# A change to a kernel

A Trainium2 kernel in raw Bass. Each change is traced through the code before it is run; then its result is given, and at the end why.

## The inputs

From the reference program:

~~~python
D_MODEL = 1024
BATCH = 1
SEQ = 256
DEPTH = 2
MIX_WIDTH = D_MODEL
DN_HEAD_DIM = 128
DN_WIDTH = D_MODEL // 2
DN_HEADS = DN_WIDTH // DN_HEAD_DIM
SB_HEAD_DIM = 64
SB_WIDTH = MIX_WIDTH - DN_WIDTH
SB_HEADS = SB_WIDTH // SB_HEAD_DIM
CONV_K = 4
CHUNK = 64
SB_BLOCK = 128
D_FF = 2816
N_EXPERTS = 8
TOP_K = 2
D_FF_EXPERT = 3584
N_DENSE = (DEPTH + 1) // 2
N_MOE = DEPTH // 2
EPS = 1e-6
IN_SPLITS = (DN_WIDTH, DN_WIDTH, DN_WIDTH, DN_WIDTH, DN_HEADS, DN_HEADS, SB_WIDTH, SB_WIDTH, SB_WIDTH)
P_IN = sum(IN_SPLITS)
kernel_name = "hybrid_deltanet_stickbreaking_moe"
_drawn_inputs = setup_inputs
def setup_inputs(seed: int = 0) -> dict:
    key = jax.random.key(seed)
    ks = jax.random.split(key, 19)
    def normal(k, shape, scale):
        return jax.random.normal(k, shape, jnp.float32) * scale
    def gain(k, shape):
        return 1.0 + 0.05 * jax.random.normal(k, shape, jnp.float32)
    x = normal(ks[0], (BATCH, SEQ, D_MODEL), 1.0)
    norm_mix_pre = gain(ks[1], (DEPTH, D_MODEL))
    norm_mix_post = gain(ks[2], (DEPTH, D_MODEL))
    norm_ffn_pre = gain(ks[3], (DEPTH, D_MODEL))
    norm_ffn_post = gain(ks[4], (DEPTH, D_MODEL))
    w_in = normal(ks[5], (DEPTH, D_MODEL, P_IN), D_MODEL ** -0.5)
    conv_w = normal(ks[6], (DEPTH, CONV_K, 3 * DN_WIDTH), CONV_K ** -0.5)
    dn_a_log = jnp.log(jax.random.uniform(ks[7], (DEPTH, DN_HEADS), jnp.float32, 1.0, 16.0))
    dt = jnp.exp(jax.random.uniform(ks[8], (DEPTH, DN_HEADS), jnp.float32, math.log(1e-3), math.log(1e-1)))
    dn_dt_bias = dt + jnp.log(-jnp.expm1(-dt))
    dn_norm_w = gain(ks[9], (DEPTH, DN_HEAD_DIM))
    sb_norm_w = gain(ks[10], (DEPTH, SB_HEAD_DIM))
    w_out = normal(ks[11], (DEPTH, MIX_WIDTH, D_MODEL), MIX_WIDTH ** -0.5)
    ffn_w_gate = normal(ks[12], (N_DENSE, D_MODEL, D_FF), D_MODEL ** -0.5)
    ffn_w_up = normal(ks[13], (N_DENSE, D_MODEL, D_FF), D_MODEL ** -0.5)
    ffn_w_down = normal(ks[14], (N_DENSE, D_FF, D_MODEL), D_FF ** -0.5)
    router_w = normal(ks[15], (N_MOE, D_MODEL, N_EXPERTS), D_MODEL ** -0.5)
    moe_w_gate = normal(ks[16], (N_MOE, N_EXPERTS, D_MODEL, D_FF_EXPERT), D_MODEL ** -0.5)
    moe_w_up = normal(ks[17], (N_MOE, N_EXPERTS, D_MODEL, D_FF_EXPERT), D_MODEL ** -0.5)
    moe_w_down = normal(ks[18], (N_MOE, N_EXPERTS, D_FF_EXPERT, D_MODEL), D_FF_EXPERT ** -0.5)
    return {"x": x, "norm_mix_pre": norm_mix_pre, "norm_mix_post": norm_mix_post,
            "norm_ffn_pre": norm_ffn_pre, "norm_ffn_post": norm_ffn_post, "w_in": w_in,
            "conv_w": conv_w, "dn_a_log": dn_a_log, "dn_dt_bias": dn_dt_bias, "dn_norm_w": dn_norm_w,
            "sb_norm_w": sb_norm_w, "w_out": w_out, "ffn_w_gate": ffn_w_gate, "ffn_w_up": ffn_w_up,
            "ffn_w_down": ffn_w_down, "router_w": router_w, "moe_w_gate": moe_w_gate,
            "moe_w_up": moe_w_up, "moe_w_down": moe_w_down}
def setup_inputs(seed=0):
    import zlib
    import numpy as np
    out = dict(_drawn_inputs(seed))
    spreads = {}
    factors = {}
    for name, (base, spread) in spreads.items():
        noise = np.random.default_rng([zlib.crc32(name.encode()), seed]).standard_normal(out[name].shape)
        drawn = base * np.exp(spread * noise) if base else spread * noise
        out[name] = __import__('jax').numpy.asarray(drawn.astype(out[name].dtype))
    for name, factor in factors.items():
        out[name] = (out[name] * factor).astype(out[name].dtype)
    return out
~~~

## The kernel

This version passes the check below. Parts that the changes do not touch are left out, as marked.

~~~python
from contextlib import ExitStack
import numpy as np
import concourse.bass as bass
from concourse import mybir
F32 = mybir.dt.float32
BF16 = mybir.dt.bfloat16
I32 = mybir.dt.int32
ALU = mybir.AluOpType
ACT = mybir.ActivationFunctionType
AX_X = mybir.AxisListType.X
P = 128
D = 1024
KD = D // P
T = 256
TT = T // P
DEPTH = 2
DN_H, DN_D = 4, 128
DN_W = DN_H * DN_D
SB_H, SB_D = 8, 64
NPR = TT * DN_H
D_FF = 2816
N_EXP = 8
FF_E = 3584
EPS = 1e-6
SLOTS = 88
ROUND_LIMITS = (SLOTS, 2 * SLOTS)
FC = 256
SLOT = 2 * KD * FC + (FC // P) * D
NSLOT = 4
PARTS = 3
LANDED = 16 * PARTS
FFN_CH = D_FF // FC
MOE_TILES = (8, 8, 8, 4)
MOE_CH = len(MOE_TILES)
MOE_AT = tuple(sum(MOE_TILES[:c]) for c in range(MOE_CH))
N_CHUNK = 8 * MOE_CH
assert sum(MOE_TILES) * P == FF_E
C_BA = 4 * DN_W
C_Q = C_BA + 2 * DN_H
IN_RANGES = (((C_BA, C_Q), (0, 640)), ((640, 1408),), ((1408, 2048),),
             ((C_Q, C_Q + 512),), ((C_Q + 512, C_Q + 1024),), ((C_Q + 1024, C_Q + 1536),))
IN_WIDTH = tuple(sum(b - a for a, b in r) for r in IN_RANGES)
N_IN = len(IN_RANGES)
N_MIX = N_IN + 2
FIRST_FFN = N_MIX
FIRST_MIX = (0, N_MIX + FFN_CH)
FIRST_MOE = 2 * N_MIX + FFN_CH
UNIT = 2048
N_OWN = NSLOT * SLOT // UNIT
N_UNIT = N_OWN + 4
def unit_queue():
    units = []
    for q in range(N_CHUNK + 1):
        e, c = divmod(q, MOE_CH)
        if q < N_CHUNK:
            units += [("g", e, c, j) for j in range(MOE_TILES[c] // 2)]
        if q:
            e1, c1 = divmod(q - 1, MOE_CH)
            units += [("d", e1, c1, j) for j in range(MOE_TILES[c1] // 2)]
        if q < N_CHUNK:
            units += [("u", e, c, j) for j in range(MOE_TILES[c] // 2)]
    return units
UNITS = {u: n for n, u in enumerate(unit_queue())}
LAST_UNIT = {}
for _u, _n in UNITS.items():
# ... lines 66 to 71 stand in the diff
C_ID = 0
C_UINC = C_ID + P
C_TRI = C_UINC + P
C_SB = C_TRI + P
C_LVL = C_SB + 3 * P
C_IOTA = C_LVL + LEVELS * P
C_W8 = C_IOTA + SLOTS
C_ALL = C_W8 + N_EXP
CONV_K = 4
CONV_T = 3 * DN_W // P
CONV_ROWS = DEPTH * CONV_K * CONV_T
R_MIX, R_FFN, R_DN, R_SB = 0, DEPTH * KD, 2 * DEPTH * KD, 2 * DEPTH * KD + DEPTH
NORM_ROWS = 2 * DEPTH * KD + 2 * DEPTH
def proj_steps():
    s = [("ba", 0, 0, 0)]
    for m in range(CONV_T):
        s.append(("conv", m, 0, 8 + m * P) if m < 5 else ("conv", m, 1, (m - 5) * P) if m < 11 else ("conv", m, 2, 0))
    s += [("z", 0, 2, P), ("z", 1, 2, P)]
    for i in range(4):
        s += [("sq", i, 3, i * P), ("sk", i, 4, i * P)]
    s += [("sv", 0, 5, 0), ("sv", 1, 5, 0)]
    return s
STEPS = proj_steps()
S_Z, S_SB, S_FILL = 13, 15, 18
def step_bank(n):
    return 4 + n % 4 if n < S_FILL else 7
BANK_PREV = {n: max((m for m in range(n) if step_bank(m) == step_bank(n)), default=None) for n in range(N_STEPS)}
LAST_STEP = {max(n for n, s in enumerate(STEPS) if s[2] == c): c for c in range(N_IN)}
def build(nc, x_in, consts, norm_mix_pre, norm_mix_post, norm_ffn_pre, norm_ffn_post, w_in, conv_w,
          dn_a_log, dn_dt_bias, dn_norm_w, sb_norm_w, w_out, ffn_gate, ffn_up, ffn_down, router_w,
          moe_gate, moe_up, moe_down, out):
    with ExitStack() as ctx:
        def sb(name, cols, dt=F32):
            return ctx.enter_context(nc.sbuf_tensor(name, [P, cols], dt))
        def sem(name):
            return ctx.enter_context(nc.semaphore(name))
        ps = ctx.enter_context(nc.psum_tensor("ps", [P, 8, 512], F32))
        def bank(b, n=1):
            return ps[:, b:b + n, :].rearrange("p b c -> p (b c)")
        ring = sb("ring", NSLOT * SLOT)
        cst = sb("cst", C_ALL)
        prm = sb("prm", CONV_ROWS + NORM_ROWS)
        headp = sb("headp", 2 * DEPTH * DN_H)
        routw = sb("routw", KD * N_EXP)
        x_sb = sb("x_sb", TT * D)
        h_sb = sb("h_sb", TT * D)
        hT_sb = sb("hT_sb", TT * D)
        late = sb("late", (N_UNIT - N_OWN) * UNIT + 512)
        late_at = [0]
        def early(cols):
            late_at[0] += cols
            return late[:, late_at[0] - cols:late_at[0]]
        wT01, wT45 = early(2 * 3 * P), early(2 * 3 * P)
        wpost = sb("wpost", D)
        qk_sb, bv_sb, kend_sb = early(DN_H * 2 * T), early(NPR * P), early(DN_H * P)
        sbq = sb("sbq", 4 * T)
        sbk = early(4 * T)
        DR_sb = sb("DR_sb", NPR * P)
        LT_sb = sb("LT_sb", NPR * P)
        AT_sb = sb("AT_sb", NPR * P)
        X_sb = sb("X_sb", NPR * P)
        XT_sb = sb("XT_sb", NPR * P)
# ... lines 134 to 139 left out
        assert late_at[0] == late.shape[1]
        small = sb("small", 416)
        rounds_i = sb("rounds_i", 1, I32)
        def v3(t, a, lo=0, n=None):
            n = n or t.shape[1] - lo
# ... lines 145 to 154 left out
        hv = v3(h_sb, TT)
        hT = v3(hT_sb, KD)
        mixT = hT
        def wT(h):
            return (wT01, DR_sb, wT45, wpost)[h // 2][:, h % 2 * 3 * P:(h % 2 + 1) * 3 * P]
        qk = qk_sb[:, :].rearrange("p (h k t) -> p h k t", h=DN_H, k=2)
        vT = v3(X_sb, DN_H)
        bv = v3(bv_sb, NPR)
        kend = v3(kend_sb, DN_H)
        sq_v, sk_v = v3(sbq, 4), v3(sbk, 4)
        DR, LT, AT, X, XT = (v3(t, NPR) for t in (DR_sb, LT_sb, AT_sb, X_sb, XT_sb))
        DF = XT
        diag_g, diag_b = LT, AT
        BT = v3(BM, NPR, 0, NPR * P)
        M1 = v3(BM, NPR, NPR * P, NPR * P // 2)
        squares = v3(BM, 8)
        Vn = v3(Vn_sb, NPR)
        S = v3(SR, DN_H, 0, DN_H * P)
        RH1 = v3(SR, DN_H, DN_H * P, DN_H * P)
        zm = v3(sbz, 2)
        sp = v3(sbp, 2)
        dn_o = v3(LT_sb, TT)
        dn_sq = v3(AT_sb, TT)
        post_tmp = (DR_sb, LT_sb)
        act_junk = (XT_sb[:, :], X_sb[:, :])
        rows = BM
        wpost_ffn = sbq[:, :]
        at = [0]
        def cols(n):
            at[0] += n
            return small[:, at[0] - n:at[0]]
        ssx, rsx, ssum = cols(2 * TT), cols(TT), cols(TT)
        mhalf = cols(16)
        negA = cols(2 * DN_H)
        nsum, rn = cols(16), cols(16)
        ba = cols(16)
        aa, sabs, sln, spl, g_log = cols(8), cols(8), cols(8), cols(8), cols(8)
        eb, beta = cols(8), cols(8)
        gsum = cols(16)
        gdiff, egl, kcoef = cols(4), cols(4), cols(4)
        eg, scoef, coefq, br = cols(8), cols(4), cols(8), cols(8)
        dss, drs = cols(8), cols(8)
        sss, srs = cols(16), cols(16)
        lg, sel1, sel2, lg2, cand, sel, gate, rank = (cols(16) for _ in range(8))
        m1, m2, mx, ge, gd, g1, g2 = (cols(2) for _ in range(7))
        cmax, cgt, ctwo = cols(1), cols(1), cols(1)
        cur_rank, cur_gate = cols(2 * TT), cols(2 * TT)
        assert at[0] <= 416
        rk, rq = rn[:, 0:8], rn[:, 8:16]
        ffn_hid = v3(LT_sb, 4)
        ffn_sg = v3(AT_sb, 4)
        moe_y = h_sb
        moe_yv = v3(h_sb, TT)
        xgT = [v3(wpost, KD, 0, KD * SLOTS), v3(AT_sb, KD, TT * SLOTS, KD * SLOTS)]
        onehot = [v3(AT_sb[:, :].bitcast(BF16), TT, j * TT * SLOTS, TT * SLOTS) for j in range(2)]
        h_part = [v3(b[:, :].bitcast(BF16), TT) for b in (DR_sb, SR, XT_sb)]
        h_rest = v3(BM, TT)
        ident_bf = sbe[:, 0:P // 2].bitcast(BF16)
        onehotT = [X_sb[0:SLOTS, j * T:(j + 1) * T] for j in range(2)]
        moe_sg = v3(BM, 8, 0, 8 * SLOTS)
        moe_hid = v3(LT_sb, 8, 0, 8 * SLOTS)
        y_tok = BM[0:SLOTS, D:2 * D]
        yT = v3(hT_sb, KD, 0, KD * SLOTS)
        ring_landed = [sem(f"ring_landed{i}") for i in range(NSLOT)]
        ring_used = sem("ring_used")
        unit_landed = [sem(f"unit_landed{i}") for i in range(N_UNIT)]
        unit_used = sem("unit_used")
        x_landed = [sem(f"x_landed{t}") for t in range(TT)]
        consts_landed, rows_landed, heads_landed, router_landed = (
            sem(n) for n in ("consts_landed", "rows_landed", "heads_landed", "router_landed"))
        wpost_landed, wpostf_landed, out_landed = (sem(n) for n in ("wpost_landed", "wpostf_landed", "out_landed"))
        params_ps, params_ready, half_ready, expA, negA_ready = (
            sem(n) for n in ("params_ps", "params_ready", "half_ready", "expA", "negA_ready"))
        ss_ready, rstd_mean, rstd_ready, h_dve, h_act = (
            sem(n) for n in ("ss_ready", "rstd_mean", "rstd_ready", "h_dve", "h_act"))
        hT_ps, hT_dve, hT_act = (sem(n) for n in ("hT_ps", "hT_dve", "hT_act"))
        proj_done, conv_base, conv_taps, conv_silu, qk_squares, z_gate, ba_copied, sb_copied = (
            sem(n) for n in ("proj_done", "conv_base", "conv_taps", "conv_silu", "qk_squares", "z_gate",
                             "ba_copied", "sb_copied"))
        norms_ps, norms_sum, norms_ready, v_ps, kT_ps = (
            sem(n) for n in ("norms_ps", "norms_sum", "norms_ready", "v_ps", "kT_ps"))
        gate_in, gate_exp, gates_ready, gcum_ps, gcum_ready, gexp_ready, coef_ready, bv_ready, kend_ready = (
            sem(n) for n in ("gate_in", "gate_exp", "gates_ready", "gcum_ps", "gcum_ready", "gexp_ready",
                             "coef_ready", "bv_ready", "kend_ready"))
        diag_ready, bc_ps, decay_in, decay_exp, decay_ready, betadecay_ready, kk_ps, LT_ready, AT_ready = (
            sem(n) for n in ("diag_ready", "bc_ps", "decay_in", "decay_exp", "decay_ready",
                             "betadecay_ready", "kk_ps", "LT_ready", "AT_ready"))
        BT_ready, M1_ps, M1_ready, XM_ps, XTM_ps, X_ready, XT_ready = (
            sem(n) for n in ("BT_ready", "M1_ps", "M1_ready", "XM_ps", "XTM_ps", "X_ready", "XT_ready"))
        vnew_ps, vnew_ready, state_ps, state_ready, ks_ps, rhs1_ready, dno_ps = (
            sem(n) for n in ("vnew_ps", "vnew_ready", "state_ps", "state_ready", "ks_ps", "rhs1_ready", "dno_ps"))
        dn_out, dn_rstd_in, dn_rstd, mixed_dn = (sem(n) for n in ("dn_out", "dn_rstd_in", "dn_rstd", "mixed_dn"))
        sbz_ps, sbz_ready, sb_soft, sb_softplus, sb_keep, sbc_ps, sb_expo, sb_weight, sb_wmask, sbo_ps = (
            sem(n) for n in ("sbz_ps", "sbz_ready", "sb_soft", "sb_softplus", "sb_keep", "sbc_ps", "sb_expo",
                             "sb_weight", "sb_wmask", "sbo_ps"))
        sb_sq, sb_ss, sb_rstd_in, sb_rstd, mixed_sb = (
            sem(n) for n in ("sb_sq", "sb_ss", "sb_rstd_in", "sb_rstd", "mixed_sb"))
        mixT_ps, mixT_dve, mixT_act = (sem(n) for n in ("mixT_ps", "mixT_dve", "mixT_act"))
        out_t0, ffn_t0, ident_landed = (sem(n) for n in ("out_t0", "ffn_t0", "ident_landed"))
        ba_landed, q01_landed = (sem(n) for n in ("ba_landed", "q01_landed"))
        part_ready, rest_ready, ident_ready = (sem(n) for n in ("part_ready", "rest_ready", "ident_ready"))
        post_ss, post_mean, post_rstd, post_w, x_ready = (
            sem(n) for n in ("post_ss", "post_mean", "post_rstd", "post_w", "x_ready"))
        gu_ps, sg_ready, hid_ready, down_done = (sem(n) for n in ("gu_ps", "sg_ready", "hid_ready", "down_done"))
        router_ps, route_step, route_exp, sel_ready, rank_ps, rounds_ready, moe_zero = (
            sem(n) for n in ("router_ps", "route_step", "route_exp", "sel_ready", "rank_ps", "rounds_ready",
                             "moe_zero"))
        cur_ready, onehot_ready, gather_ps, xg_ready, ohT_ps, ohT_ready = (
            sem(n) for n in ("cur_ready", "onehot_ready", "gather_ps", "xg_ready", "ohT_ps", "ohT_ready"))
        msg_ready, mhid_ready, y_act, y_dve, scatter_ps = (
            sem(n) for n in ("msg_ready", "mhid_ready", "y_act", "y_dve", "scatter_ps"))
        yT_act, yT_dve, yT_ps = (sem(n) for n in ("yT_act", "yT_dve", "yT_ps"))
        moe_acc = [sem(f"moe_acc{t}") for t in range(TT)]
        def bcl(ap, n):
            return ap.unsqueeze(2).broadcast_to([ap.shape[0], ap.shape[1], n])
        def bcm(ap, n):
            return ap.unsqueeze(1).broadcast_to([ap.shape[0], n, ap.shape[1]])
        def slot_of(n):
            return ring[:, (n % NSLOT) * SLOT:(n % NSLOT + 1) * SLOT]
        def chunk_landed(eng, n, extra=0):
            eng.wait_ge(ring_landed[n % NSLOT], extra + LANDED * (n // NSLOT + 1))
        def gate_up_down(n):
            s = slot_of(n)
            g = s[:, 0:KD * FC].rearrange("p (k f) -> p k f", k=KD)
            u = s[:, KD * FC:2 * KD * FC].rearrange("p (k f) -> p k f", k=KD)
            d = s[:, 2 * KD * FC:SLOT].rearrange("p (i d) -> p i d", i=FC // P)
            return g, u, d
        def unit_of(n):
            i = n % N_UNIT
            if i < 3:
                return ring[:, 3 * SLOT + i * UNIT:3 * SLOT + (i + 1) * UNIT]
# ... lines 286 to 290 left out
        def gate_ks(c, j):
            nk = 2 * 8 // MOE_TILES[c]
            return range(j * nk, (j + 1) * nk)
# ... lines 294 to 302 left out
        def per_round(r, n, a_round):
            return r * a_round + n
# ... lines 305 to 322 left out
        def half(h):
            return slice(h * 512, (h + 1) * 512)
# ... lines 325 to 329 left out
            eng.wait_ge(*((ring_used, FIRST_FFN + FFN_CH) if t else (ffn_t0, 1)))
        block = ctx.enter_context(nc.Block())
        @block.sync
        def _(sp_):
            for t in range(TT):
                sp_.dma_start(xv[:, t, :], x_in[0, t * P:(t + 1) * P, :]).then_inc(x_landed[t], 16)
            def free_slot(n):
                if n >= NSLOT:
                    sp_.wait_ge(ring_used, n - NSLOT + 1)
            def load_rest_of_parameters():
                sp_.dma_start(rows[0:CONV_ROWS, 0:P], conv_w.rearrange("l k (t p) -> (l k t) p", p=P))\
                   .then_inc(rows_landed, 16)
                sp_.dma_start(rows[R_DN:R_DN + 2, P:2 * P], dn_norm_w).then_inc(rows_landed, 16)
                sp_.dma_start(rows[R_SB:R_SB + 2, P:P + SB_D], sb_norm_w).then_inc(rows_landed, 16)
                sp_.dma_start(rows[R_SB:R_SB + 2, P + SB_D:2 * P], sb_norm_w).then_inc(rows_landed, 16)
                sp_.dma_start(cst[:, P:C_ALL], consts[:, P:C_ALL]).then_inc(consts_landed, 16)
            def load_rows(n, ranges, src):
                free_slot(n)
                dst = in_cols(n, sum(b - a for a, b in ranges))
                src = src.rearrange("(k p) c -> p k c", p=P)
                at = 0
                if n == 0:
                    (a, b), (c, d) = ranges
                    sp_.dma_start(dst[:, :, 0:b - a], src[:, :, a:b]).then_inc(ba_landed, 16)
                    sp_.dma_start(dst[:, :, 8:8 + 2 * P], src[:, :, c:c + 2 * P]).then_inc(q01_landed, 16)
                    load_rest_of_parameters()
                    for lo, hi in ((0, 3), (3, 6), (6, KD)):
                        sp_.dma_start(dst[:, lo:hi, 8 + 2 * P:], src[:, lo:hi, c + 2 * P:d])\
                           .then_inc(ring_landed[0], 16)
                    return
                for i, (a, b) in enumerate(ranges):
                    cuts = (0, KD) if i < len(ranges) - 1 else (0, 4, KD) if len(ranges) > 1 else (0, 3, 6, KD)
                    for lo, hi in zip(cuts, cuts[1:]):
                        sp_.dma_start(dst[:, lo:hi, at:at + b - a], src[:, lo:hi, a:b])\
                           .then_inc(ring_landed[n % NSLOT], 16)
                    at += b - a
            def load_mixer(L):
                for c in range(N_IN):
                    load_rows(FIRST_MIX[L] + c, IN_RANGES[c], w_in[L])
                for h in range(2):
                    load_rows(FIRST_MIX[L] + N_IN + h, ((h * 512, (h + 1) * 512),), w_out[L])
            def load_ffn(n, wg, wu, wd):
                g, u, d = gate_up_down(n)
                s = ring_landed[n % NSLOT]
                sp_.dma_start(g, wg.rearrange("(k p) f -> p k f", p=P)).then_inc(s, 16)
                sp_.dma_start(u, wu.rearrange("(k p) f -> p k f", p=P)).then_inc(s, 16)
                sp_.dma_start(d, wd.rearrange("(i p) d -> p i d", p=P)).then_inc(s, 16)
            load_mixer(0)
            for c in range(FFN_CH):
                free_slot(FIRST_FFN + c)
                f = slice(c * FC, (c + 1) * FC)
                load_ffn(FIRST_FFN + c, ffn_gate[0][:, f], ffn_up[0][:, f], ffn_down[0][f, :])
            load_mixer(1)
            def first_free(n):
                if n < 6:
                    sp_.wait_ge(ring_used, FIRST_MOE - NSLOT + 1 + n // 3)
                elif n == 6:
                    sp_.wait_ge(dno_ps, DEPTH)
                    sp_.wait_ge(sb_ss, DEPTH * TT)
                elif n >= 10:
                    sp_.wait_ge(ring_used, FIRST_MOE - 1 + (n - 10) // 3)
            def moe_loads(r, first):
                for (kind, e, c, j), n in UNITS.items():
                    if first and n < N_UNIT:
                        first_free(n)
                    else:
                        sp_.wait_ge(unit_used, per_round(r, n - N_UNIT + 1, ROUND_UNITS))
                    if kind == "d":
                        lo = (MOE_AT[c] + 2 * j) * P
                        dst = down_unit(n)
                        src = moe_down[0, e][lo:lo + 2 * P, :].rearrange("(i p) d -> p i d", p=P)
                    else:
                        f = slice(MOE_AT[c] * P, (MOE_AT[c] + MOE_TILES[c]) * P)
                        ks = gate_ks(c, j)
# ... lines 404 to 410 stand in the diff
            with sp_.If(rounds > 1):
                with sp_.Fori(1, rounds) as r:
                    moe_loads(r, False)
            for t in range(TT):
                sp_.wait_ge(x_ready, 2 * (3 * TT + t + 1))
                sp_.dma_start(out[0].rearrange("(t p) d -> p t d", p=P)[:, t, :], xv[:, t, :]).then_inc(out_landed, 16)
            sp_.wait_ge(out_landed, 32)
        @block.tensor
        def _(pe):
            mm = nc.tensor.matmul
            pe.wait_ge(ident_landed, 16)
            def param_transposes():
                pe.wait_ge(rows_landed, 16 * 6)
                nc.tensor.transpose(bank(7)[:, 0:CONV_ROWS], rows[0:CONV_ROWS, 0:P],
                                    ident[0:CONV_ROWS, 0:CONV_ROWS])
                nc.tensor.transpose(bank(7)[:, CONV_ROWS:CONV_ROWS + NORM_ROWS], rows[0:NORM_ROWS, P:2 * P],
                                    ident[0:NORM_ROWS, 0:NORM_ROWS]).then_inc(params_ps, 1)
            def transpose_h(u, t):
                for k in range(KD):
                    if k % 4 == 0:
                        pe.wait_ge(h_act if k else h_dve, TT * u + t + 1)
                    ins = nc.tensor.transpose(bank(2 * t + k // 4)[:, (k % 4) * P:(k % 4 + 1) * P],
                                              hv[:, t, k * P:(k + 1) * P], ident)
                    if k % 4 == 3:
                        ins.then_inc(hT_ps, 1)
            def hT_wait(u, t, k):
                if k < 4:
                    pe.wait_ge(hT_dve, TT * u + t + 1)
                else:
                    pe.wait_ge(hT_act, 4 * (TT * u + t) + k - 3)
            def project(L, n, tiles=None, ks=range(KD)):
                kind, i, c, col = STEPS[n]
                if BANK_PREV[n] is not None and 0 in ks:
                    pe.wait_ge(*evac_sem(L, BANK_PREV[n]))
                chunk = FIRST_MIX[L] + c
                if L == 0 and n <= 2:
                    pe.wait_ge(q01_landed if n else ba_landed, 16)
                else:
                    chunk_landed(pe, chunk)
                w = in_cols(chunk, IN_WIDTH[c])
                o = bank(step_bank(n))
                if kind == "conv" and tiles is not None:
                    for t in tiles:
                        for k in range(KD):
                            hT_wait(2 * L, t, k)
                            ins = mm(o[:, t * P:(t + 1) * P], w[:, k, col:col + P], hT[:, k, t * P:(t + 1) * P],
                                     start=(k == 0), stop=(k == KD - 1))
                elif kind in ("conv", "sq", "sk"):
                    for k in range(KD):
                        ins = mm(o[:, 0:T], w[:, k, col:col + P], hT[:, k, :], start=(k == 0), stop=(k == KD - 1))
                elif kind == "ba":
                    for t in range(TT) if tiles is None else tiles:
                        for k in range(KD):
                            hT_wait(2 * L, t, k)
                            for lo in (0, P // 2):
                                ins = mm(o[lo:lo + P // 2, t * 8:(t + 1) * 8],
                                         hT[:, k, t * P + lo:t * P + lo + P // 2], w[:, k, col:col + 8],
                                         start=(k == 0), stop=(k == KD - 1))
                else:
                    for k in ks:
                        ins = mm(o, hT[:, k, i * P:(i + 1) * P], w[:, k, col:col + 512],
                                 start=(k == 0), stop=(k == KD - 1))
                if (tiles is None or TT - 1 in tiles) and KD - 1 in ks:
# ... lines 474 to 592 left out
            def out_part(L, ks, t, hf):
                w = in_cols(FIRST_MIX[L] + N_IN + hf, 512)
                for k in ks:
                    ins = mm(bank(4 + 2 * t + hf), mixT[:, k, t * P:(t + 1) * P], w[:, k, :],
# ... lines 597 to 696 left out
            def dense_ffn():
# ... lines 698 to 717 left out
                def down(mt):
# ... lines 719 to 721 left out
                    for t in range(TT):
                        for half in range(2):
                            ins = mm(bank(4 + 2 * t + half), ffn_hid[:, mt % 4, t * P:(t + 1) * P],
                                     d[:, i, half * 512:(half + 1) * 512], start=(mt == 0), stop=(mt == n_mt - 1))
                    ins.then_inc(ring_used if i else down_done, 1)
                def last_downs():
                    for t in range(TT):
                        for mt in range(n_mt - 4, n_mt):
                            if t == 0:
                                pe.wait_ge(hid_ready, mt + 1)
                            d = gate_up_down(FIRST_FFN + mt // 2)[2]
                            for half in range(2):
                                if t == 1 and mt == n_mt - 1 and half == 1:
                                    transpose_h(2, 0)
                                ins = mm(bank(4 + 2 * t + half), ffn_hid[:, mt % 4, t * P:(t + 1) * P],
                                         d[:, mt % 2, half * 512:(half + 1) * 512],
                                         start=False, stop=(mt == n_mt - 1))
                        ins.then_inc(*((ring_used, 2) if t else (ffn_t0, 1)))
                gate_up(0, (0,))
                gate_up(1, (0,), (0,))
                transpose_h(1, 1)
                gate_up(1, (0,), (1,))
                gate_up(0, (1,))
                gate_up(1, (1,))
                for mt in range(2, n_mt):
                    gate_up(mt)
                    if mt < n_mt - 2:
                        down(mt - 2)
                last_downs()
            mixer(0)
            dense_ffn()
            mixer(1)
            pe.wait_ge(router_landed, 16)
            rw = v3(routw, KD)
            for t in range(TT):
                if t:
                    transpose_h(3, 1)
                for k in range(KD):
                    hT_wait(3, t, k)
                    ins = mm(bank(4)[:, t * 8:(t + 1) * 8], hT[:, k, t * P:(t + 1) * P], rw[:, k, :],
                             start=(k == 0), stop=(k == KD - 1))
            ins.then_inc(router_ps, 1)
            pe.wait_ge(sel_ready, 1)
            r5 = bank(5)
            mm(r5[:, 0:8], ustrict, sel[:, 0:8], start=True, stop=True)
            mm(r5[:, 8:16], ustrict, sel[:, 8:16], start=True, stop=False)
            mm(r5[:, 8:16], ones, sel[:, 0:8], start=False, stop=True)
            mm(r5[:, 16:24], ones, sel[:, 0:8], start=True, stop=False)
            mm(r5[:, 16:24], ones, sel[:, 8:16], start=False, stop=True).then_inc(rank_ps, 1)
            pe.wait_ge(rounds_ready, 1)
            rounds = pe.value_load(rounds_i[0:1, 0:1], min_val=1, max_val=3)
            def gather(r, e):
                j = e % 2
                pe.wait_ge(onehot_ready, per_round(r, TT * (e + 1), TT * N_EXP))
                if e >= 2:
                    pe.wait_ge(moe_acc[1], per_round(r, e - 1, N_EXP))
                elif e == 1:
                    pe.wait_ge(ohT_ready, per_round(r, 1, N_EXP))
                for k in range(KD):
                    for t in range(TT):
                        for n, part in enumerate(h_part):
                            ins = mm(bank(6 + k // 4)[:, (k % 4) * SLOTS:(k % 4 + 1) * SLOTS],
                                     part[:, t, k * P:(k + 1) * P], onehot[j][:, t, :],
                                     start=(t == 0 and n == 0), stop=(t == 1 and n == 2))
                    if k % 4 == 3:
                        ins.then_inc(gather_ps, 1)
            def onehot_transposes(r, e):
                pe.wait_ge(xg_ready, per_round(r, 2 * (e + 1), 2 * N_EXP))
                for t in range(TT):
# ... lines 791 to 797 stand in the diff
                    pe.wait_ge(xg_ready, per_round(r, 2 * (e + 1), 2 * N_EXP))
                if q:
                    pe.wait_ge(msg_ready if kind == "g" else mhid_ready, per_round(r, q, N_CHUNK))
                b = 0 if kind == "g" else 2
                for j in range(MOE_TILES[c] // 2):
                    n = UNITS[kind, e, c, j]
                    landed(r, n)
                    w = gate_unit(n, c)
                    for i, k in enumerate(gate_ks(c, j)):
                        for m in range(MOE_TILES[c]):
                            o = bank(b + m // 4)[:, m % 4 * SLOTS:(m % 4 + 1) * SLOTS]
                            for lo in (0, P // 2):
                                ins = mm(o[lo:lo + P // 2, :], w[:, i, m * P + lo:m * P + lo + P // 2],
                                         xgT[e % 2][:, k, :], start=(k == 0 and m % 4 == 0), stop=(k == KD - 1),
                                         skip_group_check=True)
                    ins.then_inc(unit_used, 1)
            def m_down(r, e, c):
                pe.wait_ge(mhid_ready, per_round(r, MOE_CH * e + c + 1, N_CHUNK))
                if e and c == 0:
                    pe.wait_ge(yT_act, per_round(r, e, N_EXP))
                    pe.wait_ge(yT_dve, per_round(r, e, N_EXP))
                for j in range(MOE_TILES[c] // 2):
                    n = UNITS["d", e, c, j]
                    landed(r, n)
                    d = down_unit(n)
                    for i in range(2):
                        first, last = c == 0 and j == 0 and i == 0, c == MOE_CH - 1 and j == MOE_TILES[c] // 2 - 1 and i == 1
                        for m in range(KD):
                            o = bank(4 + m // 4)[:, m % 4 * SLOTS:(m % 4 + 1) * SLOTS]
                            for lo in (0, P // 2):
                                ins = mm(o[lo:lo + P // 2, :], d[:, i, m * P + lo:m * P + lo + P // 2],
                                         moe_hid[:, 2 * j + i, :], start=(first and m % 4 == 0), stop=last,
                                         skip_group_check=True)
                    ins.then_inc(unit_used, 1)
            def y_transposes(r, e):
                pe.wait_ge(yT_act, per_round(r, e + 1, N_EXP))
                pe.wait_ge(yT_dve, per_round(r, e + 1, N_EXP))
                if e < N_EXP - 1:
                    pe.wait_ge(ohT_ready, per_round(r, e + 2, N_EXP))
                for m in range(KD):
                    ins = nc.tensor.transpose(bank(6 + m // 4)[0:SLOTS, m % 4 * P:(m % 4 + 1) * P], yT[:, m, :], ident)
                ins.then_inc(yT_ps, 1)
            def scatter(r, e, t):
                if t == 0:
                    pe.wait_ge(ohT_ready, per_round(r, e + 1, N_EXP))
                    pe.wait_ge(y_act, per_round(r, e + 1, N_EXP))
                    pe.wait_ge(y_dve, per_round(r, e + 1, N_EXP))
                elif e < N_EXP - 1:
                    pe.wait_ge(moe_acc[0], per_round(r, e + 1, N_EXP))
                for half in range(2):
                    ins = mm(bank(scatter_bank(e, t) + half), onehotT[e % 2][:, t * P:(t + 1) * P],
                             y_tok[:, half * 512:(half + 1) * 512], start=True, stop=True)
                ins.then_inc(scatter_ps, 1)
            pe.wait_ge(part_ready, 3 * TT)
            pe.wait_ge(ident_ready, 1)
            with pe.Fori(0, rounds) as r:
                gather(r, 0)
                for e in range(N_EXP):
                    m_in(r, "g", e, 0)
                    if e:
                        m_down(r, e - 1, MOE_CH - 1)
                    else:
                        onehot_transposes(r, 0)
                    m_in(r, "u", e, 0)
                    if e:
                        y_transposes(r, e - 1)
                    m_in(r, "g", e, 1)
                    if e:
                        scatter(r, e - 1, 0)
                    m_down(r, e, 0)
                    if e:
                        scatter(r, e - 1, 1)
                    m_in(r, "u", e, 1)
                    m_in(r, "g", e, 2)
                    if e < N_EXP - 1:
                        gather(r, e + 1)
                    m_down(r, e, 1)
                    if e < N_EXP - 1:
                        onehot_transposes(r, e + 1)
                    m_in(r, "u", e, 2)
                    m_in(r, "g", e, 3)
                    m_down(r, e, 2)
                    m_in(r, "u", e, 3)
                m_down(r, N_EXP - 1, MOE_CH - 1)
                y_transposes(r, N_EXP - 1)
                for t in range(TT):
                    scatter(r, N_EXP - 1, t)
                for t in range(TT):
                    pe.wait_ge(moe_acc[t], per_round(r, N_EXP, N_EXP))
        @block.scalar
        def _(act):
# ... lines 889 to 895 left out
            def pre_squares(u, t):
                for hf in range(2):
                    if u == 0:
                        act.wait_ge(x_landed[t], 16)
                    else:
                        act.wait_ge(x_ready, 2 * (TT * (u - 1) + t) + hf + 1)
                    A(act_junk[t][:, half(hf)], xv[:, t, half(hf)], ACT.Square, scale=D ** -0.5,
                      accum_out=ssx[:, 2 * t + hf:2 * t + hf + 1]).then_inc(ss_ready, 1)
            def normalise(u, t):
                act.wait_ge(rstd_ready, TT * u + t + 1)
                A(hv[:, t, half(1)], xv[:, t, half(1)], ACT.Copy, scale=rsx[:, t:t + 1]).then_inc(h_act, 1)
# ... lines 907 to 913 left out
            def post_squares(u, wait, src, t):
                wait(act, t)
                for hf in range(2):
                    if hf and u < 3:
                        act.wait_ge(post_w, 2 * (TT * u + t) + 1)
                    A(act_junk[t][:, half(hf)], src(t, hf), ACT.Square, scale=D ** -0.5,
                      accum_out=ssx[:, 2 * t + hf:2 * t + hf + 1]).then_inc(post_ss, 1)
# ... lines 921 to 926 left out
            def bank_half(t, hf):
                return bank(4 + 2 * t + hf)
            def conv_dst(m):
                return (qk[:, m, 1, :] if m < 4 else qk[:, m - 4, 0, :] if m < 8 else vT[:, m - 8, :])
            def mixer(L):
# ... lines 932 to 976 left out
                def sb_copy(n):
                    kind, i = STEPS[n][0], STEPS[n][1]
                    act.wait_ge(*step_sem(L, n))
                    if kind == "sv":
                        dst, src = hv[:, i, DN_W:D], bank(step_bank(n))
                    else:
                        dst, src = (sq_v if kind == "sq" else sk_v)[:, i, :], bank(step_bank(n))[:, 0:T]
                    A(dst, src, ACT.Copy).then_inc(sb_copied, 1)
# ... lines 985 to 1061 left out
            def onehotT_copy(r, e):
                act.wait_ge(ohT_ps, per_round(r, e + 1, N_EXP))
                A(onehotT[e % 2], bank(6)[0:SLOTS, 0:T], ACT.Copy).then_inc(ohT_ready, 1)
            def yT_copy(r, e):
                act.wait_ge(unit_used, per_round(r, LAST_UNIT["d", e, MOE_CH - 1] + 1, ROUND_UNITS))
                A(yT[:, 0:4, :], bank(4)[:, 0:4 * SLOTS].rearrange("p (a b) -> p a b", a=4), ACT.Copy).then_inc(yT_act, 1)
            def y_copy(r, e):
                act.wait_ge(yT_ps, per_round(r, e + 1, N_EXP))
                A(y_tok[:, 0:512], bank(6)[0:SLOTS, :], ACT.Copy).then_inc(y_act, 1)
            def m_silu(r, e, c):
                q = MOE_CH * e + c
                act.wait_ge(unit_used, per_round(r, LAST_UNIT["g", e, c] + 1, ROUND_UNITS))
                if q:
                    act.wait_ge(mhid_ready, per_round(r, q, N_CHUNK))
# ... lines 1076 to 1091 left out
            for t in range(TT):
                post_squares(3, lambda eng, t: eng.wait_ge(moe_acc[t], rounds * N_EXP),
                             lambda t, hf: moe_yv[:, t, half(hf)], t)
        @block.vector
        def _(dve):
            V = nc.vector
            def normalise(u, t):
                dve.wait_ge(rstd_ready, TT * u + t + 1)
                V.tensor_scalar(hv[:, t, half(0)], xv[:, t, half(0)], rsx[:, t:t + 1], None, ALU.mult)\
# ... lines 1101 to 1105 left out
            def post_weight(u, through, source, w, t):
                through(dve, t)
                for n, hf in enumerate((1, 0)):
                    if n and u < 3:
                        dve.wait_ge(post_ss, 2 * (TT * u + t) + 1)
                    V.tensor_tensor(post_tmp[t][:, half(hf)], source(t, hf), w[:, half(hf)], ALU.mult)\
                        .then_inc(post_w, 1)
            def residual(u, t):
                dve.wait_ge(post_rstd, TT * u + t + 1)
                dve.wait_ge(post_w, 2 * (TT * u + t + 1))
                for hf in range(2):
                    V.scalar_tensor_tensor(xv[:, t, half(hf)], post_tmp[t][:, half(hf)], rsx[:, t:t + 1],
                                           xv[:, t, half(hf)], ALU.mult, ALU.add).then_inc(x_ready, 1)
# ... lines 1119 to 1124 left out
            def bank_half(t, hf):
                return bank(4 + 2 * t + hf)
            def conv_dst(m):
                return (qk[:, m, 1, :] if m < 4 else qk[:, m - 4, 0, :] if m < 8 else vT[:, m - 8, :])
            def mixer(L):
# ... lines 1130 to 1234 left out
                def inverse_first(g):
                    s = slice(4 * g, 4 * g + 4)
# ... lines 1237 to 1240 left out
                def inverse_left(l, g):
                    s = slice(4 * g, 4 * g + 4)
# ... lines 1243 to 1246 left out
                def inverse_copy(l, g):
                    s = slice(4 * g, 4 * g + 4)
                    dve.wait_ge(XTM_ps, 2 * (6 * L + l - 1) + g + 1)
                    V.tensor_copy(XT[:, s, :], bank(4 + g).rearrange("p (a b) -> p a b", a=4)).then_inc(XT_ready, 1)
                def inverse_last(g):
                    s, hb = slice(4 * g, 4 * g + 4), P // 2
# ... lines 1253 to 1347 left out
            def first_max(src, best, chosen):
                step(V.tensor_reduce(best, tv(src), AX_X, ALU.max))
                step(V.tensor_tensor(tv(cand), tv(src), bcl(best, N_EXP), ALU.is_equal))
# ... lines 1351 to 1381 left out
            def choose(r, e):
# ... lines 1383 to 1386 left out
                dve.wait_ge(cur_ready, per_round(r, 2 * (e + 1), 2 * N_EXP))
# ... lines 1388 to 1390 left out
            def gathered(r, e):
                for b in range(2):
                    dve.wait_ge(gather_ps, per_round(r, 2 * e + b + 1, 2 * N_EXP))
# ... lines 1394 to 1396 left out
            def yT_copy(r, e):
                dve.wait_ge(unit_used, per_round(r, LAST_UNIT["d", e, MOE_CH - 1] + 1, ROUND_UNITS))
                V.tensor_copy(yT[:, 4:8, :], bank(5)[:, 0:4 * SLOTS].rearrange("p (a b) -> p a b", a=4)).then_inc(yT_dve, 1)
            def y_copy(r, e):
                dve.wait_ge(yT_ps, per_round(r, e + 1, N_EXP))
                V.tensor_copy(y_tok[:, 512:D], bank(7)[0:SLOTS, :]).then_inc(y_dve, 1)
            def accumulate(r, e):
# ... lines 1404 to 1406 left out
                for t in range(TT):
                    dve.wait_ge(scatter_ps, per_round(r, TT * e + t + 1, TT * N_EXP))
# ... lines 1409 to 1411 left out
                for t in range(TT):
                    dve.wait_ge(moe_acc[t], per_round(r, e + 1, N_EXP))
            def m_hidden(r, e, c):
                q = MOE_CH * e + c
                dve.wait_ge(unit_used, per_round(r, LAST_UNIT["u", e, c] + 1, ROUND_UNITS))
                dve.wait_ge(msg_ready, per_round(r, q + 1, N_CHUNK))
# ... lines 1418 to 1441 left out
            for t in range(TT):
                post_weight(3, lambda eng, t: None, lambda t, hf: moe_yv[:, t, half(hf)], wpost_ffn, t)
                residual(3, t)
        @block.gpsimd
        def _(pool):
# ... lines 1447 to 1453 left out
            def rsqrt(dst, src, scale, mid, done, n_mid):
                G.tensor_scalar(src, src, scale, EPS, ALU.mult, ALU.add).then_inc(mid, 1)
                pool.wait_ge(mid, n_mid)
                G.tensor_tensor(dst, src, mhalf[:, 0:src.shape[1]], ALU.pow).then_inc(done, 1)
# ... lines 1458 to 1474 left out
            def mixer(L):
# ... lines 1476 to 1484 left out
                for m in range(8):
                    pool.wait_ge(conv_silu, CONV_T * L + m + 1)
                    src = qk[:, m, 1, :] if m < 4 else qk[:, m - 4, 0, :]
                    if m == 0:
                        pool.wait_ge(params_ps, 1)
                    G.tensor_tensor(squares[:, m, :], src, src, ALU.mult).then_inc(qk_squares, 1)
# ... lines 1491 to 1497 left out
                def blocks(l, g):
                    s = slice(4 * g, 4 * g + 4)
# ... lines 1500 to 1573 left out
def kernel(**inputs):
# ... lines 1575 to 1578 left out
    for name in _INS:
        a = np.ascontiguousarray(inputs[name])
        arrays[f"in_{name}"] = a
        args.append(nc.dram_tensor(f"in_{name}", a.shape, mybir.dt.from_np(a.dtype), kind="ExternalInput").ap())
# ... lines 1583 to 1588 left out
~~~

## The check

Each version is built for the chip and then run in the instruction-level simulator with its race detector on. The run must end, and the outputs must be finite and agree with the reference within bounds. A version can fail by a data race, a semaphore race, a deadlock, NaN or inf, wrong values, a read of memory that it has not written, or a refusal by the build. The simulator fills memory that was never written with NaN and refuses most reads of bytes that still belong to an earlier tile.

## Change 1, to the kernel above

~~~diff
--- before.py
+++ after.py
@@ -66,6 +66,8 @@
     LAST_UNIT[_u[:3]] = _n
 ROUND_UNITS = len(UNITS)
 assert ROUND_UNITS % N_UNIT == 0
+HALVES = 2
+IN_FLIGHT = 3
 N_STEPS = 25
 ROUTE_GD = 15
 LEVELS = 7
@@ -404,7 +406,14 @@
                         dst = gate_unit(n, c)
                         src = (moe_gate if kind == "g" else moe_up)[0, e][ks.start * P:ks.stop * P, f]\
                             .rearrange("(k p) f -> p k f", p=P)
-                    sp_.dma_start(dst, src).then_inc(unit_landed[n % N_UNIT], 16)
+                    rows_at = dst.shape[1] // HALVES
+                    for i in range(HALVES):
+                        if first and n:
+                            ago = HALVES * n + i - IN_FLIGHT
+                            sp_.wait_ge(unit_landed[ago // HALVES % N_UNIT],
+                                        16 * (HALVES * (ago // HALVES // N_UNIT) + ago % HALVES + 1))
+                        part = slice(i * rows_at, (i + 1) * rows_at)
+                        sp_.dma_start(dst[:, part, :], src[:, part, :]).then_inc(unit_landed[n % N_UNIT], 16)
             moe_loads(0, True)
             sp_.wait_ge(rounds_ready, 1)
             rounds = sp_.value_load(rounds_i[0:1, 0:1], min_val=1, max_val=3)
@@ -791,7 +800,8 @@
                     ins = mm(bank(6)[0:SLOTS, t * P:(t + 1) * P], onehot[e % 2][:, t, :], ident_bf, start=True, stop=True)
                 ins.then_inc(ohT_ps, 1)
             def landed(r, n):
-                pe.wait_ge(unit_landed[n % N_UNIT], per_round(r, 16 * (n // N_UNIT + 1), 16 * ROUND_UNITS // N_UNIT))
+                pe.wait_ge(unit_landed[n % N_UNIT],
+                           per_round(r, 16 * HALVES * (n // N_UNIT + 1), 16 * HALVES * ROUND_UNITS // N_UNIT))
             def m_in(r, kind, e, c):
                 q = MOE_CH * e + c
                 if kind == "g" and c == 0:
~~~

### Trace

1. The hunks, in order.
 - Hunk 1 adds the constants `HALVES = 2` and `IN_FLIGHT = 3`.
 - Hunk 2, in `moe_loads` on the sync queue, replaces one DMA per unit by two DMAs over halves of axis 1 of `dst` and `src`. Both increment `unit_landed[n % N_UNIT]` by 16. In the first round, for `n > 0`, a wait on some `unit_landed` precedes each half.
 - Hunk 3, in `landed` on the tensor queue, doubles the threshold and the per-round step.
 - Buffers touched: the unit areas in `ring` and `late`. No PSUM bank and no new allocation.

2. Constants. `SLOT` = 2·8·256 + 2·1024 = 6144. `N_OWN` = 4·6144/2048 = 12 and `N_UNIT` = 16. Each expert has 4+4+4+2 = 14 units of each kind, so `ROUND_UNITS` = 3·14·8 = 336, and 336/16 = 21 uses of each unit area per round. The assert holds.

3. Do the halves cover the whole unit? For a gate or up unit with 8 tiles, `nk = 2 * 8 // MOE_TILES[c]` = 2, so `rows_at` = 1 and the halves are rows 0 and 1. With 4 tiles `nk` = 4, `rows_at` = 2, and the halves are rows 0:2 and 2:4. A down unit has two rows, since `lo:lo + 2 * P` is rearranged to i = 2. The bodies of `gate_unit` and `down_unit` are left out, but the consumers index `w[:, i, ...]` and `d[:, i, ...]`, so axis 1 is the row axis. Both `dst` and `src` get the same `part` slice on axis 1. The destination keeps partitions on dim 0, so the partition rule for DMAs is met. Coverage closes.

4. Does the consumer see the full unit? The wait is `16 * HALVES * (n // N_UNIT + 1)`. For n = 0 it is 32, the sum of both halves. For n = 16 it is 64, for n = 335 it is 32·21 = 672. In round r the step is 32·336//16 = 672, which matches. Could increments for the next use reach the threshold early? The reload of area n waits `unit_used` at `n - N_UNIT + 1`, which the tensor engine raises after its matmuls of unit n − 16, and those follow `landed`. So at 32 both DMAs of the first use are needed. This wait closes as the full count of everything issued on that semaphore.

5. The pacing wait with a negative index. At n = 1, i = 0: `ago` = 2 + 0 − 3 = −1. Then −1 // 2 = −1, modulo 16 gives area 15; −1 // 16 = −1 and −1 % 2 = 1, so the value is 16·(−2 + 1 + 1) = 0. The wait is `unit_landed[15] >= 0`, which is met at once. It orders nothing, and blocks nothing.

6. The next trip: n = 1, i = 1. `ago` = 2 + 1 − 3 = 0, so the wait is `unit_landed[0] >= 16`. What has been issued on that semaphore? At n = 0 the guard `first and n` is false, so both halves of unit 0 were started with no wait between them, each with `.then_inc(unit_landed[n % N_UNIT], 16)`. The semaphore may climb to 32, and both DMAs may be in flight while the wait looks for 16. Can only the first half meet it? Step 7 tests this.

7. Does the common queue make half 0 complete before half 1? The Trainium skill's page on DMA states that completion is not FIFO per issuing engine, that the sixteen increments come from engines which finish independently, and that two DMAs in flight sharing one semaphore can fill an intermediate count from each other's completions. Thus 16 can be reached by half 0, by half 1, or by a mixture. Nothing between the two starts waits on the first. The wait can be met by different increments.

8. Is that one trip only? At n = 2, i = 0, `ago` = 1, the wait is `unit_landed[0] >= 32`: the full count, unambiguous. At n = 2, i = 1, `ago` = 2, the wait is `unit_landed[1] >= 16`. Half 3 was issued at n = 1, i = 1, after a wait on area 0 only, so halves 2 and 3 are both outstanding. A middle trip, n = 20, i = 1: `ago` = 38, unit 19, area 3, value 16·(2·1 + 0 + 1) = 48. The first use contributed 32, and both halves of unit 19 are already issued. Last, n = 335, i = 1: `ago` = 668, unit 334, area 14, value 16·(2·20 + 1) = 656, with both halves of unit 334 issued. Every i = 1 trip has the flaw, because `IN_FLIGHT` = 3 is odd and the awaited half is always a first half whose sibling is already started.

9. Could some other wait order the siblings? Between half 0 and half 1 of a unit n ≥ 1 the queue waits only for half 2n − 2, the first half of the unit before. Half 2n is not awaited until n + 1, i = 1. `first_free(n)` and `unit_used` stand before both halves and concern earlier readers. So the siblings stay unordered.

10. Comparison with other split loads that are printed. `chunk_landed` waits for `LANDED` = 48 per use, the sum of three parts (its `extra` argument's uses are not printed). The early parts of chunk 0, by contrast, get their own semaphores `ba_landed` and `q01_landed`. The printed waits therefore do not need an intermediate count on a shared semaphore; the new one does.

11. Does the ambiguity spoil data? The pacing wait only limits the number of DMAs in flight; no reader depends on it. Reuse is guarded by `first_free` or `unit_used`, and reading by the full count of step 4. So no data race and no wrong values follow from it.

12. Deadlock? The sync queue waits for DMAs it has already issued, and those need no further instruction. The highest target, 656, lies below the 672 that the area reaches in round 0. Later rounds have `first` false and skip the pacing. No cycle appears. The build sees only slices with contiguous last dims; nothing illegal is visible.

13. Weighing. Coverage, thresholds, reuse and progress hold. The remaining fault is the wait for an odd multiple of 16 on `unit_landed` while both halves of that unit are outstanding. It is present from n = 1, i = 1 on every schedule, as a structural ambiguity, before any MoE unit is consumed. With the race detector on, the forecast is a semaphore race at the wait `unit_landed[0] >= 16`. The doubt left is whether the detector treats two DMAs of one queue as ordered, which the skill's account of completion contradicts.

Verdict before the run: it fails with a semaphore race (chance of passing: 10 in 100).

### Result

The version failed with a semaphore race.

~~~text
SemaphoreRace: SP (I-172) waits for semaphore $105 unit_landed0 >= 16, which can be met by SP (I-166) (incremented it to 16) and also by SP (I-167) (incremented it to 32): on hardware the wait may pass after either.
~~~

## Trying a fix

Steps 6 to 8 found it: `unit_landed0 >= 16` (I-172) is that wait; I-166 and I-167 are unit 0's two unordered halves. A repair can pace on full counts. A separate semaphore for each half of each unit area would add 16 to a nearly full set.

~~~diff
--- before.py
+++ after.py
@@ -412,5 +412,5 @@
                             ago = HALVES * n + i - IN_FLIGHT
                             sp_.wait_ge(unit_landed[ago // HALVES % N_UNIT],
-                                        16 * (HALVES * (ago // HALVES // N_UNIT) + ago % HALVES + 1))
+                                        16 * HALVES * (ago // HALVES // N_UNIT + 1))
                         part = slice(i * rows_at, (i + 1) * rows_at)
                         sp_.dma_start(dst[:, part, :], src[:, part, :]).then_inc(unit_landed[n % N_UNIT], 16)
~~~

Every pacing target becomes a multiple of 32: unit 0 gives 32, unit 19 gives 64, unit 334 gives 672, each the sum of all increments issued so far. Reloads follow on the same queue. At n = 1, i = 0 the target stays 0. At most three halves remain in flight; second halves wait longer, only for DMAs already issued, so no deadlock. The remaining risk is a fault in the doubled DMAs that the race hid. Chance of passing: 91 in 100.

The patched version passed the check.

The run confirms that pacing on full counts removes the race; it does not test the split alone, and the patched version was not run on a chip. The patch cures the fault but adds more order than needed: in the first round a second half now starts with at most its sibling in flight. "At most three halves remain in flight" holds in the first round only. "Nearly full" is inferred from `$105` and the printed `sem` calls.

## Why change 1 failed

A count below the sum of the increments in flight on one semaphore does not say which DMA landed; this rests on the message and on the Trainium skill's DMA page.

On a chip the wait could pass early, but it only limits DMAs in flight. Before the change no wait stood between the loads for pacing: one DMA per unit raised its semaphore, and `landed` waited for its whole count.

The trace in hindsight. Steps 6 and 7 decided it. One step is false: step 12 says "The highest target, 656"; at `n` = 335, `i` = 0, `ago` is 667, unit 333, area 13, and the target is 16·(2·20 + 1 + 1) = 672. That equals the 672 the area reaches, so the wait is still satisfiable and no deadlock follows. Step 3 leaned on the unprinted bodies of `gate_unit` and `down_unit`, and step 10 left the uses of `extra` open. The first result settles the doubt of step 13: the detector does not treat the increments of these two DMAs of one queue as ordered. The patched version keeps the shared semaphores, so the coverage, thresholds and reuse of steps 3 and 4 apply to it unchanged.

To carry over. When several DMAs share a semaphore, as the parts of a split load do, check every wait for a count below their sum: while more than one of them is in flight it cannot tell which landed, even if all were issued from one queue.
